# A change to a kernel

A Trainium2 kernel in raw Bass. Each change is traced through the code before it is run; then its result is given, and at the end why.

## The inputs

From the reference program:

~~~python
D_MODEL = 1024
BATCH = 1
SEQ = 256
DEPTH = 1
HEAD_DIM = 64
FOX_HEADS = 8
NSA_HEADS = 8
NSA_GROUPS = 2
NSA_HPG = NSA_HEADS // NSA_GROUPS
BRANCH_WIDTH = 512
N_BRANCH = 2
N_NSA_BRANCH = 3
ROPE_DIM = HEAD_DIM // 4
ROPE_THETA = 500000.0
Q_BLOCK = 128
CMP_LEN = 32
CMP_STRIDE = 16
CMP_HIDDEN = 2 * HEAD_DIM
SLC_LEN = 64
SLC_TOP = 16
WINDOW = 512
FORGET_BIAS_INIT = 4.0
FORCED_SCORE = 1e9
NEG_INF = -1e30
PEER_HEADS = 8
N_KEYS = 128
N_EXPERTS = N_KEYS * N_KEYS
PEER_QDIM = 256
PEER_TOPK = 16
PEER_CHUNK = 128
RMS_EPS = 1e-6
KV_WIDTH = NSA_GROUPS * HEAD_DIM
IN_SPLITS = (BRANCH_WIDTH, BRANCH_WIDTH, BRANCH_WIDTH, FOX_HEADS, BRANCH_WIDTH,
             KV_WIDTH, KV_WIDTH, KV_WIDTH, KV_WIDTH, KV_WIDTH, KV_WIDTH,
             NSA_HEADS * N_NSA_BRANCH, N_BRANCH * D_MODEL)
D_IN = sum(IN_SPLITS)
DELTA_HEAD_DIM = 128
DELTA_WIDTH = D_MODEL // 2
N_DELTA_HEADS = DELTA_WIDTH // DELTA_HEAD_DIM
SHORT_CONV = 5
CHUNK = 64
POOL_WINDOWS = (2, 4, 8, 16)
def setup_inputs(seed=0):
    out = dict(first_inputs(seed))
    for name, value in second_inputs(seed + 1).items():
        if name != "x":
            out[name + "_2"] = value
    return out
def setup_inputs(seed=0):
    import zlib
    import numpy as np
    out = dict(_drawn_inputs(seed))
    spreads = {}
    factors = {'norm_mix': 4.918,
     'fox_f_bias': 16.986,
     'nsa_cmp_pos': 7.747,
     'norm_ffn': 17.191,
     'norm_mix_w_2': 3.113,
     'head_norm_w_2': 5.809,
     'pool_scale_2': 4.03,
     'norm_ffn_w_2': 4.252,
     'norm_final_w_2': 8.081}
    for name, (base, spread) in spreads.items():
        noise = np.random.default_rng([zlib.crc32(name.encode()), seed]).standard_normal(out[name].shape)
        drawn = base * np.exp(spread * noise) if base else spread * noise
        out[name] = __import__('jax').numpy.asarray(drawn.astype(out[name].dtype))
    for name, factor in factors.items():
        out[name] = (out[name] * factor).astype(out[name].dtype)
    return out
~~~

## The kernel

This version passes the check below. Parts that the changes do not touch are left out, as marked.

~~~python
import concourse.bass as bass
from concourse import mybir
from contextlib import ExitStack
F32 = mybir.dt.float32
F32R = mybir.dt.float32r
U32 = mybir.dt.uint32
ALU = mybir.AluOpType
ACT = mybir.ActivationFunctionType
AX = mybir.AxisListType
P = 128
D = 1024
KB = D // P
S = 256
NT = S // P
HW = 1024
PW = 2048
BANK = 512
DH = 64
HEADS = 8
NCMP, CMP_LEN, CMP_STRIDE = 15, 32, 16
TOPK = 16
NKEYS = 128
NEXP, CAP = 16, 32
EPS = 1e-6
NEG = -1e30
SCALE = DH ** -0.5
RING1, RING2, RING3 = 8, 8, 16
class Link:
    def __init__(self, eng, sem, n=0):
        self.eng, self.sem, self.n = eng, sem, n
# ... lines 31 to 34 left out
class Carve:
    def __init__(self, tile):
        self.tile, self.at = tile, 0
    def __call__(self, *shape):
        n = 1
        for x in shape:
            n *= x
        part = self.tile[:, self.at:self.at + n]
        self.at += n
        names = "abcd"[:len(shape)]
        if len(shape) > 1:
            part = part.rearrange(f"p ({' '.join(names)}) -> p {' '.join(names)}", **dict(zip(names, shape)))
        return part
# ... lines 48 to 58 left out
def build_kernel(nc, A, out):
    ctx = ExitStack()
    with ctx:
        def sb(stack, name, shape, dt=F32):
            return stack.enter_context(nc.sbuf_tensor(name, shape, dt))
        stage_sems = []
        def lasting_sem(name):
            return ctx.enter_context(nc.semaphore(name))
        def sem(name):
            stage_sems.append(nc.alloc_semaphore(name))
            return stage_sems[-1]
# ... lines 70 to 74 left out
        ident = sb(ctx, "ident", [P, P])
# ... lines 76 to 78 left out
        ps = ctx.enter_context(nc.psum_tensor("ps", [P, 8, BANK], F32))
        arena = sb(ctx, "arena", [P, NKEYS * S])
# ... lines 81 to 87 left out
        ring2_sems = [lasting_sem(f"ring2_loaded{i}") for i in range(RING2)], lasting_sem("ring2_used")
        consts_loaded = sem("consts_loaded")
        chain_act, chain_dve = lasting_sem("chain_act"), lasting_sem("chain_dve")
        links = {}
        def link(eng, name, s):
            old = links.get(name)
            links[name] = Link(eng, s, old.n if old else 0)
            return links[name]
        class T:
            pass
        T.nc, T.A, T.ctx, T.sb, T.sem, T.link, T.ps = nc, A, ctx, sb, sem, link, ps
        T.chain_act, T.chain_dve = chain_act, chain_dve
        T.ident, T.h, T.gains, T.ss = ident, h, gains, ss
        T.out, T.arena = out, arena
        T.ring1_tile = ring1_tile
        T.ring1, T.ring2_sems, T.ring3_sems = ring1, ring2_sems, ring3_sems
        def stream1(g):
            return A["stream1"][g]
        T.stream1 = stream1
        def stream2(g):
            return A["stream2"][g]
        T.stream2 = stream2
        x_loaded = sem("x_loaded")
        with nc.Block() as block:
# ... lines 112 to 117 left out
            def _(act):
                act.dma_start(gains[:, :, :], A["gains"]).then_inc(consts_loaded, 16)
                act.dma_start(ident[:, :], A["ident"]).then_inc(consts_loaded, 16)
                act.wait_ge(consts_loaded, 32)
                act.wait_ge(x_loaded, 16)
        T.hT, T.conv_w, T.ab_w = hT, conv_w, ab_w
        T.ring2 = Ring([arena[:, i * PW:(i + 1) * PW] for i in range(RING2)], *ring2_sems)
        second = Carve(arena[:, RING2 * PW:])
        T.utok, T.pool_m, T.qkv = second(2, NT, 256), second(NT, 4, S), second(12, S)
        T.z = arena[:, 14 * PW:14 * PW + DHEADS * S].rearrange("p (h s) -> p h s", h=DHEADS)
        T.split_stack = ExitStack()
# ... lines 129 to 136 left out
    T.parts = r("h_parts", (2, KB, S))
    T.w_parts = r("w_parts", (2, 2, HW))
def front(T, name, gain, ring, g0, groups, small, refill, xs=None, late_gates=None):
    nc, ps, hT, h, ss = T.nc, T.ps, T.hT, T.h, T.ss
    sem = T.sem
# ... lines 142 to 148 left out
    stack = ExitStack()
# ... lines 150 to 153 left out
        for mode, pieces, dst, func in groups:
# ... lines 155 to 167 left out
    with nc.Block() as block:
# ... lines 169 to 172 left out
        def _(act):
            for t in range(NT):
                nc.scalar.activation(xs[:, t, :], h[:, t, :], ACT.Square, accum_out=ss[:, t:t + 1]).then_inc(squares_done, 1)
            act.wait_ge(mean_done, 1)
            nc.scalar.activation(ss[:, 2:4], ss[:, 2:4], ACT.Sqrt).then_inc(root_done, 1)
# ... lines 178 to 194 left out
            def body(group, p, n, i):
                mode, dst, func = group
# ... lines 197 to 203 left out
                nc.scalar.activation(dst[:, i * 4 + p, :], ps[:, n % 4, :], func).then_inc(bank_free, 1)
# ... lines 205 to 214 left out
        def _(dve):
            link = T.link(dve, "dve", T.chain_dve)
            dve.wait_ge(squares_done, NT)
            nc.vector.tensor_scalar(ss[:, 2:4], ss[:, 0:2], 1.0 / D, EPS, ALU.mult, ALU.add).then_inc(mean_done, 1)
# ... lines 219 to 298 left out
def mixer1(T):
    nc, A, ps, sem = T.nc, T.A, T.ps, T.sem
    stack = ExitStack()
    sb = lambda name, shape: T.sb(stack, name, shape)
    h, hT, ident, ring = T.h, T.hT, T.ident, T.ring1
# ... lines 304 to 320 left out
    def refill(sync):
        for g in range(RING1, G_MIXED + RING1):
            ring.issue(sync, g, T.stream1(g))
            if g == RING1:
                for dst, name in loads:
                    sync.dma_start(dst, A[name]).then_inc(mix_consts, 16)
# ... lines 327 to 385 left out
    with nc.Block() as block:
# ... lines 387 to 477 left out
        def _(dve):
            link = T.link(dve, "dve", T.chain_dve)
            nc.vector.memset(kb[:, :, :, NCMP:], 0.0).then_inc(kb_ready, 1)
            for j in range(2):
                tok = proj[:, KC + j, :].rearrange("p (a b) -> p a b", b=16)
                for lh in range(2):
                    nc.vector.tensor_tensor(
# ... lines 485 to 487 left out
                        ALU.add).then_inc(kb_ready, 1)
            nc.vector.tensor_scalar(ft[:, 0, :], ps[:, 4, 0:S], fbias[:, 0:1], None, ALU.add).then_inc(fz_ready, 1)
# ... lines 490 to 520 left out
FOX, CMP, SLC, WIN = range(4)
def attention(T, stack, proj, vtok, gates, clog, kcmp, vcmp, causal, mask_cmp, sel8,
              gate_split_high, gate_split_low, gate_unit, gate_keep, gate_keep_late):
    nc, A, ps, sem = T.nc, T.A, T.ps, T.sem
    ring = T.ring1
    yT = T.carve(2, 4, S)
    LB = 3
# ... lines 528 to 544 left out
    with nc.Block() as block:
# ... lines 546 to 554 left out
        def _(pe):
# ... lines 556 to 579 left out
            def transposes(n):
# ... lines 581 to 585 left out
                for q in range(4):
                    for b in range(blocks):
                        cols = slice(0, NCMP) if kind == CMP else slice(b * P, (b + 1) * P)
# ... lines 589 to 614 left out
        def _(dve):
            link = T.link(dve, "dve", T.chain_dve)
            def mask_max(n):
# ... lines 618 to 627 left out
                nc.vector.tensor_tensor(quad(x), sc(n)[:, :, :, 0:w],
                                        m.unsqueeze(1).unsqueeze(1).broadcast_to([P, 2, 2, w]), ALU.add).then_inc(masked, 1)
# ... lines 630 to 632 left out
            def normalise(n):
# ... lines 634 to 645 left out
                nc.vector.tensor_tensor(x, x, stat[:, n % LB, 3, :].unsqueeze(2).broadcast_to([P, 4, w]), ALU.mult).then_inc(p_ready, 1)
# ... lines 647 to 652 left out
        def _(act):
            def exps(n):
# ... lines 655 to 657 left out
                for q in range(4):
                    x = lg[:, n % LB, q, 0:w]
                    nc.scalar.activation(x, x, ACT.Exp, bias=stat[:, n % LB, 1, q:q + 1], scale=SCALE,
                                         accum_out=stat[:, n % LB, 2, q:q + 1]).then_inc(exp_done, 1)
# ... lines 662 to 689 left out
    T.yT, T.proj = yT, proj
def merge_and_peer(T):
    nc, A, ps, sem, ring = T.nc, T.A, T.ps, T.sem, T.ring1
    h, hT, ident = T.h, T.hT, T.ident
    arena, yT, proj = T.arena, T.yT, T.proj
    stack = ExitStack()
# ... lines 696 to 714 left out
    top, place = carve(2, TOPK), carve(TOPK).bitcast(U32)
# ... lines 716 to 746 left out
    uses, turn, before = {}, [], []
# ... lines 748 to 781 left out
    with nc.Block() as block:
# ... lines 783 to 996 left out
        def _(act):
# ... lines 998 to 1001 left out
            def squares(t, b):
                act.wait_ge(res_done, 2 * t + b + 1)
                cols = slice(b * BANK, (b + 1) * BANK)
                nc.scalar.activation(xs[:, t, cols], h[:, t, cols], ACT.Square,
                                     accum_out=ssq[:, 2 * t + b:2 * t + b + 1]).then_inc(squares_done, 1)
            def root(t):
                act.wait_ge(mean_done, t + 1)
                nc.scalar.activation(ssq[:, 8 + t:9 + t], ssq[:, 6 + t:7 + t], ACT.Sqrt).then_inc(root_done, 1)
# ... lines 1010 to 1044 left out
            def weights(u):
                act.wait_ge(max_ready, u + 1)
                nc.scalar.activation(expw[:, u % 3, :], top[:, u % 2, :], ACT.Exp, bias=low_max[:, u % 3, 0:1],
                                     accum_out=expsum[:, u % 3, 0:1]).then_inc(exp_done, 1)
            def second_root(t):
                act.wait_ge(fin_mean, t + 1)
                nc.scalar.activation(fss[:, t, 6:8], fss[:, t, 4:6], ACT.Sqrt).then_inc(fin_root, 1)
# ... lines 1052 to 1096 left out
            for j in range(1, QUADS):
# ... lines 1098 to 1136 left out
                if j == QUADS // NT + 2:
                    act.wait_ge(fin_h, 1)
                    nc.scalar.activation(xs2[0], h[:, 0, :], ACT.Square, accum_out=fss[:, 0, 0:1]).then_inc(fin_sq, 1)
                if j == QUADS // NT + 3:
                    act.wait_ge(fin_g, 1)
                    act.wait_ge(fin_sq, 1)
                    nc.scalar.activation(xs2[0], gained[0], ACT.Square, accum_out=fss[:, 0, 1:2]).then_inc(fin_sq, 1)
# ... lines 1144 to 1152 left out
            for b in range(2):
                cols = slice(b * BANK, (b + 1) * BANK)
                act.wait_ge(fin_h, 2 + b)
                nc.scalar.activation(xs2[1][:, cols], h[:, 1, cols], ACT.Square, accum_out=fss[:, 1, b:b + 1]).then_inc(fin_sq, 1)
                if b == 0:
                    act.wait_ge(fin_g, 2)
                    act.wait_ge(fin_sq, 3)
                    nc.scalar.activation(xs2[1][:, cols], gained[1][:, cols], ACT.Square, accum_out=fss[:, 1, 2:3]).then_inc(fin_sq, 1)
# ... lines 1161 to 1164 left out
            for n in range(F_UNITS // 2):
# ... lines 1166 to 1169 left out
                dst, func = (T.qkv[:, 2 * n:2 * n + 2, :], ACT.Copy) if n < 6 else (T.z[:, 2 * n - 12:2 * n - 10, :], ACT.Silu)
                nc.scalar.activation(dst.rearrange("p c s -> p (c s)"), ps[:, n % 4, :], func).then_inc(f_kept, 1)
        @block.vector
        def _(dve):
            link = T.link(dve, "dve", T.chain_dve)
            for c in range(4):
# ... lines 1176 to 1182 left out
                nc.vector.tensor_tensor(merged[:, 2 * c:2 * c + 2, :].rearrange("p b s -> p (b s)"),
                                        mt[:, c % 2, 0, :], mt[:, c % 2, 1, :], ALU.add).then_inc(merge_ready, 1)
            def residual(t, b):
# ... lines 1186 to 1190 left out
                nc.vector.tensor_tensor(x, x, ps[:, 4 + 2 * t + b, :], ALU.add).then_inc(res_done, 1)
            def mean(t):
# ... lines 1193 to 1195 left out
                nc.vector.scalar_tensor_tensor(ssq[:, 6 + t:7 + t], ssq[:, 2 * t + 1:2 * t + 2], 1.0 / D, ssq[:, 4 + t:5 + t],
                                               ALU.mult, ALU.add).then_inc(mean_done, 1)
            def scale(t):
                dve.wait_ge(root_done, t + 1)
                link(nc.vector.reciprocal(ssq[:, 10 + t:11 + t], ssq[:, 8 + t:9 + t]))
                for b in range(2):
                    cols = slice(b * BANK, (b + 1) * BANK)
                    nc.vector.tensor_scalar(xs[:, t, cols], h[:, t, cols], ssq[:, 10 + t:11 + t], None, ALU.mult).then_inc(scaled, 1)
# ... lines 1204 to 1254 left out
            def experts_of(u):
# ... lines 1256 to 1260 left out
                nc.vector.scalar_tensor_tensor(idx[:, u % 3, :], i12[:, 0, :], float(NKEYS), i12[:, 1, :],
                                               ALU.mult, ALU.add).then_inc(idx_ready, 1)
            def dots(i):
                j, n0, size = groups[i]
                for n in range(n0, n0 + size):
                    u, k = n // TOPK, n % TOPK
                    dve.wait_ge(landed[place_of(n)], 16 * turn[n])
                    nc.vector.tensor_tensor_reduce(slot(n)[:, 0:D], slot(n)[:, 0:D], xrow(j // (QUADS // NT)), 1.0, 0.0,
                                                   ALU.mult, ALU.add, act_in[:, u % 2, k:k + 1]).then_inc(dot_done, 1)
# ... lines 1270 to 1278 left out
            def second_scale(t):
                dve.wait_ge(fin_root, t + 1)
                nc.vector.reciprocal(fss[:, t, 8:10], fss[:, t, 6:8]).then_inc(fin_inv, 1)
                dve.wait_ge(fin_inv, t + 1)
                for b in range(2):
                    cols = slice(b * BANK, (b + 1) * BANK)
                    nc.vector.tensor_scalar(xs2[t][:, cols], gained[t][:, cols], fss[:, t, 9:10], None, ALU.mult).then_inc(fin_scaled, 1)
# ... lines 1286 to 1333 left out
            for j in range(1, QUADS):
                for n, i in enumerate(of_quad(j)):
# ... lines 1336 to 1343 left out
                    if n == 0 and j == QUADS // NT + 1:
                        dve.wait_ge(slot_free, FIRST)
                        nc.vector.tensor_tensor(h[:, 0, :], h[:, 0, :], ps[:, 4:6, :].rearrange("p b d -> p (b d)"), ALU.add).then_inc(fin_h, 1)
# ... lines 1347 to 1350 left out
                    if n == 0 and j == QUADS // NT + 4:
# ... lines 1352 to 1355 left out
                        nc.vector.scalar_tensor_tensor(fss[:, 0, 5:6], fss[:, 0, 4:5], EPS, fss[:, 0, 2:3], ALU.mult, ALU.add).then_inc(fin_mean, 1)
# ... lines 1357 to 1369 left out
            for b in range(2):
                cols = slice(b * BANK, (b + 1) * BANK)
# ... lines 1372 to 1375 left out
                nc.vector.tensor_tensor(h[:, 1, cols], h[:, 1, cols], ps[:, 6 + b, :], ALU.add).then_inc(fin_h, 1)
                dve.wait_ge(fin_h, 2 + b)
                nc.vector.tensor_tensor(gained[1][:, cols], h[:, 1, cols], gain[:, cols], ALU.mult).then_inc(fin_g, 1)
# ... lines 1379 to 1388 left out
            nc.vector.scalar_tensor_tensor(fss[:, 1, 5:6], fss[:, 1, 3:4], 1.0 / D, fss[:, 1, 2:3], ALU.mult, ALU.add).then_inc(fin_mean, 1)
# ... lines 1390 to 1397 left out
class ExpertRing:
# ... lines 1399 to 1401 left out
    def piece(self, i):
        place = i % RING3
        if place < RING2:
            place = (place + G2_EXP) % RING2
# ... lines 1406 to 1408 left out
DHEADS, DK, CH = 4, 128, 64
NU = NT * 2 * DHEADS
# ... lines 1411 to 1414 left out
def second_block(T):
    nc, A, ps, sem = T.nc, T.A, T.ps, T.sem
    h, hT, ident = T.h, T.hT, T.ident
    ring = T.ring2
    high = T.arena[:, RING2 * PW:]
    T.expert_ring = ExpertRing(T.arena, *T.ring3_sems)
    stack = ExitStack()
    sb = lambda name, *shape: T.sb(stack, name, [P, *shape])
# ... lines 1423 to 1428 left out
    oT = more(KB, S)
# ... lines 1430 to 1432 left out
    ones = sb("ones", P)
# ... lines 1434 to 1436 left out
    head_norm = sb("head_norm", 1)
# ... lines 1438 to 1446 left out
    T.low = T.sb(stack, "low", [P, 4 * PW])
# ... lines 1448 to 1460 left out
    pool_ps, pool_sb, pool2_ps, g_in, g_exp, al_exp, a_in = (sem(f"pl_{n}") for n in ("ps", "sb", "ps2", "g_in", "g_exp", "al_exp", "a_in"))
    with nc.Block() as block:
        @block.sync
        def _(sync):
            for dst, name in loads:
                sync.dma_start(dst, A[name]).then_inc(c2, 16)
        @block.scalar
        def _(act):
# ... lines 1469 to 1481 left out
            for i in range(2):
                act.wait_ge(ss_sb, i + 1)
                nc.scalar.activation(rs[:, 8 * i:8 * i + 8], rs[:, 8 * i:8 * i + 8], ACT.Sqrt, scale=(float(DK), 1.0)[i]).then_inc(root, 1)
# ... lines 1485 to 1504 left out
        def _(dve):
# ... lines 1506 to 1524 left out
            nc.vector.tensor_tensor(abr[:, 0, :, :, :], abr[:, 0, :, :, :], dtb, ALU.add).then_inc(g_in, 1)
# ... lines 1526 to 1533 left out
            for i in range(2):
                dve.wait_ge(ss_ps, i + 1)
                nc.vector.tensor_scalar(rs[:, eight(i)], ps[:, (7, 0)[i], eight(i)], EPS, None, ALU.add).then_inc(ss_sb, 1)
            for i in range(2):
                dve.wait_ge(root, i + 1)
                link(nc.vector.reciprocal(rs[:, eight(i)], rs[:, eight(i)]))
                nc.vector.tensor_tensor(diag[:, eight(i), :], ident[:, :].unsqueeze(1).broadcast_to([P, 8, P]),
                                        rs[:, eight(i)].unsqueeze(2).broadcast_to([P, 8, P]), ALU.mult).then_inc(diag_ready, 1)
# ... lines 1542 to 1614 left out
def delta(T, stack, z, oT, masks, inc, inc_own, decay_mask, eye_own, same_chunk, ones, head_norm, tok2, qkT, beta, g_):
    nc, A, ps, sem = T.nc, T.A, T.ps, T.sem
    h, ident, ring = T.h, T.ident, T.ring2
    low_c = Carve(T.low[:, :])
    high_c = Carve(T.arena[:, RING2 * PW:])
    kb_, vb, kdec, qdec = (low_c(NU, P) for _ in range(4))
    by_unit = lambda: high_c(2, NT, DHEADS, CH)
    at, qkm, x_, xT = (by_unit() for _ in range(4))
# ... lines 1623 to 1625 left out
    g_src, b_src = src(2, NT, DHEADS, CH), src(2, NT, DHEADS, CH)
    scal = T.sb(stack, "scal", [P, 6, NU])
    egl = T.sb(stack, "egl", [P, NT, 2, 2, DHEADS])
    grp = lambda x, b: x[:, 4 * b:4 * b + 4, :]
    own = lambda x, b: x[:, b % 2, b // 2, :, :]
    bank4 = lambda b: ps[:, b, :].rearrange("p (h c) -> p h c", h=DHEADS)
    bank_own = lambda b: ps[:, b, 0:DHEADS * CH].rearrange("p (h c) -> p h c", h=DHEADS)
    halves = [slice(0, CH), slice(CH, P)]
# ... lines 1634 to 1639 left out
    with nc.Block() as block:
        @block.vector
        def _(dve):
            link = T.link(dve, "dve", T.chain_dve)
            full = [P, NT, DHEADS, CH]
            for d in range(2):
                nc.vector.tensor_tensor(g_src[:, d, :, :, :], g_[:, :, d, :].unsqueeze(3).broadcast_to(full),
                                        inc_own[:, d, :].unsqueeze(1).unsqueeze(1).broadcast_to(full), ALU.mult).then_inc(src_ready, 1)
# ... lines 1648 to 1650 left out
            for d in range(2):
                nc.vector.tensor_tensor(b_src[:, d, :, :, :], beta[:, :, d, :].unsqueeze(3).broadcast_to(full),
                                        eye_own[:, :].unsqueeze(1).unsqueeze(1).broadcast_to(full), ALU.mult).then_inc(src_ready, 1)
            cum = scal[:, 0, :].rearrange("p (t d h) -> p t d h", t=NT, d=2)
            for d in range(2):
                dve.wait_ge(row_ps, d + 1)
                link(nc.vector.tensor_tensor(qkm[:, d, :, :, :], ps[:, 4 + d, :].rearrange("p (t h c) -> p t h c", t=NT, h=DHEADS),
                                             cum[:, :, d, :].unsqueeze(3).broadcast_to(full), ALU.subtract))
                rows = qkm[:, d, :, :, :].rearrange("p t h c -> p (t h) c")
                nc.vector.scalar_tensor_tensor(rows, rows, 0.0, decay_mask[:, d, :].unsqueeze(1).broadcast_to([P, NT * DHEADS, CH]),
                                               ALU.min, ALU.add).then_inc(d2_in, 1)
            for d in range(2):
                dve.wait_ge(d2_ready, d + 1)
                dve.wait_ge(brow_ps, d + 1)
                link(nc.vector.tensor_tensor(side(at, d), side(qkm, d), ps[:, 6 + d, :], ALU.mult))
            dve.wait_ge(kq_ps, 1)
            pairs = ps[:, 4:6, :].rearrange("p t (h a c) -> p t h a c", h=DHEADS, a=2)
            for d in range(2):
                for t in range(NT):
                    nc.vector.tensor_tensor(at[:, d, t, :, :], at[:, d, t, :, :], pairs[:, t, :, 1, :], ALU.mult)
                    nc.vector.tensor_tensor(qkm[:, d, t, :, :], qkm[:, d, t, :, :], pairs[:, t, :, 0, :], ALU.mult)
# ... lines 1672 to 1674 left out
        def _(pool):
            pool.wait_ge(eg_ready, 4)
            for d in range(2):
                for t in range(NT):
                    col = 63 if d == 0 else 0
                    ends = eg[:, :, d, t, :].rearrange("p c (h s) -> p c h s", h=DHEADS)[:, :, :, col]
                    last = nc.gpsimd.tensor_copy(egl[:, t, d, :, :], ends)
            last.then_inc(egl_ready, 1)
            for b in range(4):
                rows = eg[:, :, b % 2, b // 2, :].rearrange("p c (h s) -> p h c s", h=DHEADS)
                cols = slice((b // 2) * P, (b // 2 + 1) * P)
                nc.gpsimd.tensor_tensor(grp(qdec, b).rearrange("p h (c s) -> p h c s", c=2),
                                        qkT[:, 0, :, cols].rearrange("p h (c s) -> p h c s", c=2), rows, ALU.mult)
        @block.scalar
        def _(act):
            for d in range(2):
                act.wait_ge(d2_in, d + 1)
                nc.scalar.activation(side(qkm, d), side(qkm, d), ACT.Exp).then_inc(d2_ready, 1)
# ... lines 1693 to 1700 left out
        def _(pe):
# ... lines 1702 to 1709 left out
            for d in range(2):
                for ch, rows in enumerate(halves):
                    nc.tensor.matmul(ps[:, 2 * ch + d, :], ones[rows, :], side(g_src, d)[rows], start=True, stop=True).then_inc(row_ps, 1)
# ... lines 1713 to 1717 left out
            for t in range(NT):
                for hd in range(DHEADS):
                    for ch, rows in enumerate(halves):
                        cols = slice(t * P + ch * CH, t * P + (ch + 1) * CH)
                        last = nc.tensor.matmul(ps[rows, 4 + t, hd * P:(hd + 1) * P].rearrange("p (a c) -> p a c", a=2), qkT[:, 1, hd, cols],
                                                qkT[:, 0:2, hd, cols], start=True, stop=True)
            last.then_inc(kq_ps, 1)
    spare = T.arena[:, RING2 * PW + 8192 + 1024:]
    low_tri, low_p = (spare[:, 512 * i:512 * (i + 1)].rearrange("p (a h c) -> p a h c", a=2, h=DHEADS) for i in range(2))
# ... lines 1727 to 1731 left out
    with nc.Block() as block:
        @block.gpsimd
        def _(pool):
            for n in range(STEPS):
# ... lines 1736 to 1740 left out
                nc.gpsimd.tensor_tensor(alt(n), own(at, b), masks[:, b % 2, lev, :].unsqueeze(1).broadcast_to([P, 4, CH]),
                                        ALU.mult).then_inc(alt_ready, 1)
                if 12 <= n < 16:
                    g = n - 12
                    nc.gpsimd.tensor_tensor(grp(kdec, g), tok2[:, 0, g // 2, :, :],
                                            scal[:, 2, 4 * g:4 * g + 4].unsqueeze(2).broadcast_to([P, 4, P]), ALU.mult)
        @block.tensor
        def _(pe):
            def inner(n):
# ... lines 1750 to 1758 left out
                for q in range(4):
                    for rows in halves:
                        rhs = own(x_, b)[rows, q, :] if lev else eye_own[rows, :]
                        last = nc.tensor.matmul(ps[rows, n % 2, q * CH:(q + 1) * CH], alt(n)[rows, q, :], rhs, start=True, stop=True)
                last.then_inc(p_ps, 1)
            def outer(n):
# ... lines 1765 to 1770 left out
                for q in range(4 if lev < LEVELS - 1 else 0):
                    for rows in halves:
                        last = nc.tensor.matmul(ps[rows, 2 + 2 * (n % 2), q * CH:(q + 1) * CH], own(xT, b)[rows, q, :], pb(n)[rows, q, :],
                                                start=True, stop=True)
                for q in range(4):
                    for rows in halves:
                        last = nc.tensor.matmul(ps[rows, 3 + 2 * (n % 2), q * CH:(q + 1) * CH], pb(n)[rows, q, :], own(xT, b)[rows, q, :],
                                                start=True, stop=True)
                last.then_inc(xx_ps, 1)
            inner(0)
            for n in range(STEPS):
                if n + 1 < STEPS:
                    inner(n + 1)
                outer(n)
        @block.scalar
        def _(act):
            for n in range(4, STEPS):
                act.wait_ge(p_ps, n + 1)
                if n >= 6:
                    act.wait_ge(xx_ps, n - 5)
                nc.scalar.activation(pb(n), bank_own(n % 2), ACT.Copy).then_inc(p_sb, 1)
        @block.vector
        def _(dve):
            eye = eye_own[:, :].unsqueeze(1).broadcast_to([P, 4, CH])
            for n in range(STEPS):
                lev, b = n // 4, n % 4
                if lev == 0:
                    dve.wait_ge(p_ps, n + 1)
                    nc.vector.tensor_tensor(own(x_, b), eye, bank_own(n % 2), ALU.subtract).then_inc(x_done, 1)
                    dve.wait_ge(alt_ready, n + 1)
                    nc.vector.tensor_tensor(own(xT, b), eye, alt(n), ALU.subtract).then_inc(x_done, 1)
                else:
                    dve.wait_ge(xx_ps, n - 3)
                    dve.wait_ge(x_done, xs_after(n - 4))
                    if lev < LEVELS - 1:
                        nc.vector.tensor_tensor(own(x_, b), own(x_, b), bank_own(2 + 2 * (n % 2)), ALU.subtract).then_inc(x_done, 1)
                    nc.vector.tensor_tensor(own(xT, b), own(xT, b), bank_own(3 + 2 * (n % 2)), ALU.subtract).then_inc(x_done, 1)
                if 8 <= n < 16:
                    g = n % 4
                    dst, src, by = ((kb_, tok2[:, 0], scal[:, 3, :]), (vb, tok2[:, 1], all_units(beta)))[n // 4 - 2]
                    nc.vector.tensor_tensor(grp(dst, g), src[:, g // 2, :, :],
                                            by[:, 4 * g:4 * g + 4].unsqueeze(2).broadcast_to([P, 4, P]), ALU.mult)
    later = Carve(T.arena[:, RING2 * PW + eg_at:])
    wT, u_ = later(NU, P), later(NU, P)
# ... lines 1815 to 1826 stand in the diff
        t, lo = c // 2, CH * (c % 2)
        return c, (2 * t + d) * 4, slice(lo, lo + CH), t, c % 2
    with nc.Block() as block:
        @block.tensor
        def _(pe):
            for b in range(4):
                for q in range(4):
                    u = 4 * b + q
                    for ch, rows in enumerate(halves):
                        last = nc.tensor.matmul(ps[:, 3 * (b % 2) + ch, q * CH:(q + 1) * CH], kb_[rows, u, :], own(xT, b)[rows, q, :],
                                                start=True, stop=True)
                last.then_inc(wu_ps, 1)
                for q in range(4):
                    u = 4 * b + q
                    for rows in halves:
                        last = nc.tensor.matmul(ps[rows, 3 * (b % 2) + 2, q * P:(q + 1) * P], own(xT, b)[rows, q, :], vb[rows, u, :],
                                                start=True, stop=True)
                last.then_inc(wu_ps, 1)
                if b >= 1:
                    pe.wait_ge(w_sb, b)
                    pe.wait_ge(u_sb, b)
            pe.wait_ge(w_sb, 4)
# ... lines 1849 to 1861 stand in the diff
                    for d in range(2):
                        c, u0, cols, t, half = place(st, d)
                        pe.wait_ge(s_sb, 2 * (st - 1) + d + 1)
                        for q in range(4):
                            last = nc.tensor.matmul(ps[cols, 2 + d, q * P:(q + 1) * P], wT[:, u0 + q, cols], state[st][:, d, q, :],
                                                    start=True, stop=True)
                        last.then_inc(v_ps, 1)
                    outputs(st - 1, 1)
                for d in range(2 if st < 3 else 0):
                    c, u0, cols, t, half = place(st, d)
                    pe.wait_ge(v_sb, 2 * st + d + 1)
                    for q in range(4):
                        last = nc.tensor.matmul(ps[:, 6 + d, q * P:(q + 1) * P], kdec[cols, u0 + q, :], vnew[st % 2][cols, d, q, :],
                                                start=True, stop=True)
                    last.then_inc(s_ps, 1)
                pe.wait_ge(v_sb, 2 * st + 1)
# ... lines 1878 to 1893 stand in the diff
            for b in range(4):
# ... lines 1895 to 1900 stand in the diff
                    if st:
                        dve.wait_ge(v_ps, n - 1)
                        if st >= 2:
                            dve.wait_ge(o_ps, n - 3)
                        nc.vector.tensor_tensor(vnew[st % 2][cols, d, :, :], u_[cols, u0:u0 + 4, :], bank4(2 + d)[cols],
# ... lines 1906 to 1911 stand in the diff
                    dve.wait_ge(s_ps, n + 1)
                    if st == 0:
                        nc.vector.tensor_copy(state[1][:, d, :, :], bank4(6 + d)).then_inc(s_sb, 1)
                    else:
                        dve.wait_ge(s_sb, n - 1)
                        for q in range(4):
# ... lines 1918 to 1952 stand in the diff
        def _(sync):
            for i in range(RING2):
                sync.wait_ge(ring.used, G2_EXP - RING2 + i + 1)
                sync.dma_start(T.expert_ring.piece(i), A["experts_in"][0, i // KB, i % KB]).then_inc(T.expert_ring.loaded[i], 16)
        @block.tensor
        def _(pe):
            for c in range(4):
                ring.arrived(pe, G2_OUT + c)
                w = ring.piece(G2_OUT + c).rearrange("p (k c) -> p k c", k=KB)
                for t in range(NT):
                    for k in range(KB):
                        last = nc.tensor.matmul(ps[:, c, t * S:(t + 1) * S], oT[:, k, t * P:(t + 1) * P], w[:, k, :],
                                                start=(k == 0), stop=(k == KB - 1))
                last.then_inc(ring.used, 1)
        @block.vector
        def _(dve):
            for c in range(4):
                dve.wait_ge(ring.used, G2_OUT + c + 1)
                x = h[:, :, 256 * c:256 * (c + 1)]
                nc.vector.tensor_tensor(x, x, ps[:, c, :].rearrange("p (t c) -> p t c", t=NT), ALU.add).then_inc(res2, 1)
    stack.close()
    experts(T)
def experts(T):
    nc, A, ps, sem = T.nc, T.A, T.ps, T.sem
    h, hT, ident, ring = T.h, T.hT, T.ident, T.expert_ring
    expert_stack = ExitStack()
    low2 = T.sb(expert_stack, "low2", [P, 3 * PW])
    low_c, over_xs, over_hT = Carve(low2), Carve(low2), Carve(hT[:, :, :].rearrange("p k s -> p (k s)"))
    xs = low_c(NT, D)
    xg = low_c(KB, NEXP * CAP)
    r_tile = lambda name, *shape: expert_stack.enter_context(nc.sbuf_tensor(name, [P, *shape], F32R))
    onehot = r_tile("onehot", NT, NEXP * CAP)
    xs_parts = r_tile("xs_parts", 2, NT, D)
    yb, sg, hh = over_xs(D), over_xs(BANK), over_xs(BANK)
    hidT = over_hT(4, P)
    stack = ExitStack()
    sb = lambda name, *shape: T.sb(stack, name, [P, *shape])
    router_w, ones, iota_s, tokid = sb("router_w", KB, NEXP), sb("ones2", P), sb("iota_s", S), sb("tokid", NT)
    probs, st = sb("probs", NT, NEXP), sb("st", 3, NT)
    pT = T.sb(stack, "probsT", [NEXP, 2, S])
    gate, place, place_f = T.sb(stack, "gate", [NEXP, CAP]), T.sb(stack, "place2", [NEXP, CAP], U32), T.sb(stack, "place_f", [NEXP, CAP])
    rep = T.sb(stack, "rep", [NEXP, 2, 4, CAP])
    diag = T.sb(stack, "diag", [NEXP, NEXP, CAP])
    cols = sb("cols", 2, NEXP)
    xe = sb("xe", KB, CAP)
    og = sb("og", S)
    loads = [(router_w[:, :, :], "router_w"), (ones[:, :], "ones"), (iota_s[:, :], "iota_s"), (tokid[:, :], "tokid")]
    c3 = sem("expert_consts")
    def refill(sync):
        for dst, name in loads:
            sync.dma_start(dst, A[name]).then_inc(c3, 16)
        for i in range(RING2, RING3):
# ... lines 2005 to 2016 left out
    with nc.Block() as block:
        @block.vector
        def _(dve):
            link = T.link(dve, "dve", T.chain_dve)
            lgt = ps[:, 4, 0:NT * NEXP].rearrange("p (t e) -> p t e", t=NT)
            link(nc.vector.reduce_max(st[:, 0, :], lgt, AX.X))
            nc.vector.tensor_tensor(probs[:, :, :], lgt, st[:, 0, :].unsqueeze(2).broadcast_to([P, NT, NEXP]), ALU.subtract).then_inc(ex_sub, 1)
            dve.wait_ge(ex_exp, 1)
            link(nc.vector.reduce_sum(st[:, 1, :], probs[:, :, :], AX.X))
            link(nc.vector.reciprocal(st[:, 2, :], st[:, 1, :]))
            nc.vector.tensor_tensor(probs[:, :, :], probs[:, :, :], st[:, 2, :].unsqueeze(2).broadcast_to([P, NT, NEXP]), ALU.mult).then_inc(ex_p, 1)
# ... lines 2028 to 2030 left out
            for r in range(CAP // 8):
                eight = slice(8 * r, 8 * r + 8)
                cur, nxt = pT[:, r % 2, :], pT[:, 1 - r % 2, :]
                link(nc.vector.max(gate[:, eight], cur))
                link(nc.vector.max_index(place[:, eight], gate[:, eight], cur))
                if r < CAP // 8 - 1:
                    link(nc.vector.match_replace(nxt, gate[:, eight], cur, -1.0))
            link(nc.vector.tensor_copy(place_f[:, :], place[:, :]))
            nc.vector.tensor_copy(rep[:, 0, :, :], place_f[:, :].unsqueeze(1).broadcast_to([NEXP, 4, CAP]))
            nc.vector.tensor_copy(rep[:, 1, :, :], gate[:, :].unsqueeze(1).broadcast_to([NEXP, 4, CAP]))
            nc.vector.tensor_tensor(diag[:, :, :], place_f[:, :].unsqueeze(1).broadcast_to([NEXP, NEXP, CAP]),
                                    ident[0:NEXP, 0:NEXP].unsqueeze(2).broadcast_to([NEXP, NEXP, CAP]), ALU.mult).then_inc(rep_ready, 1)
            dve.wait_ge(cols_ps, 1)
            nc.vector.tensor_copy(cols[:, :, :], ps[:, 6, 0:2 * NEXP].rearrange("p (a e) -> p a e", a=2))
# ... lines 2045 to 2062 left out
        def _(pe):
            pe.wait_ge(ex_p, 1)
            for t in range(NT):
                last = nc.tensor.transpose(ps[0:NEXP, 5, t * P:(t + 1) * P], probs[:, t, :], ident[:, :])
            last.then_inc(pt_ps, 1)
            pe.wait_ge(rep_ready, 1)
            for a in range(2):
                last = nc.tensor.transpose(ps[:, 6, a * NEXP:(a + 1) * NEXP], rep[:, a, :, :].rearrange("p c s -> p (c s)"), ident[0:NEXP, 0:NEXP])
            last.then_inc(cols_ps, 1)
            nc.tensor.matmul(ps[:, 7, :], ones[0:NEXP, :], diag[:, :, :].rearrange("p e s -> p (e s)"), start=True, stop=True).then_inc(bc_ps, 1)
# ... lines 2073 to 2091 left out
    with nc.Block() as block:
# ... lines 2093 to 2111 left out
        def _(pe):
            def expert(pair, odd, opening=False, closing=False):
# ... lines 2114 to 2124 left out
                for i in range(4):
                    last = nc.tensor.transpose(ps[:, 4, i * P:(i + 1) * P], hh[:, i * P:(i + 1) * P], ident[:, :])
# ... lines 2127 to 2156 left out
        def _(act):
# ... lines 2158 to 2166 left out
            for half in range(2):
                for t in range(NT):
                    cols_h = slice(half * BANK, (half + 1) * BANK)
                    act.wait_ge(h_ready, 2 * half + t + 1)
                    nc.scalar.activation(junk, h[:, t, cols_h], ACT.Square,
                                         accum_out=ssq[:, 2 * half + t:2 * half + t + 1]).then_inc(o_squares, 1)
                    act.wait_ge(o_squares, 2 * half + t + 1)
            act.wait_ge(o_mean, 1)
            nc.scalar.activation(ss[:, 2:4], ss[:, 2:4], ACT.Sqrt).then_inc(o_root, 1)
# ... lines 2176 to 2179 left out
        def _(dve):
# ... lines 2181 to 2192 left out
            for half in range(2):
                for t in range(NT):
                    cols_h = slice(half * BANK, (half + 1) * BANK)
                    dve.wait_ge(out_ps, 2 * half + t + 1)
                    nc.vector.tensor_tensor(h[:, t, cols_h], h[:, t, cols_h], ps[:, 2 * t + half, :], ALU.add).then_inc(h_ready, 1)
            dve.wait_ge(o_squares, 4)
            link(nc.vector.tensor_tensor(ss[:, 0:2], ssq[:, 0:2], ssq[:, 2:4], ALU.add))
            nc.vector.tensor_scalar(ss[:, 2:4], ss[:, 0:2], 1.0 / D, EPS, ALU.mult, ALU.add).then_inc(o_mean, 1)
            dve.wait_ge(o_root, 1)
            nc.vector.reciprocal(ss[:, 2:4], ss[:, 2:4]).then_inc(o_recip, 1)
# ... lines 2203 to 2214 left out
def host_arrays(inputs):
# ... lines 2216 to 2225 left out
    cols = lambda g: g.reshape(KB, P).T
# ... lines 2227 to 2314 left out
        return np.stack([cos, sin], axis=1)
# ... lines 2316 to 2346 left out
~~~

## The check

Each version is built for the chip and then run in the instruction-level simulator with its race detector on. The run must end, and the outputs must be finite and agree with the reference within bounds. A version can fail by a data race, a semaphore race, a deadlock, NaN or inf, wrong values, a read of memory that it has not written, or a refusal by the build. The simulator fills memory that was never written with NaN and refuses most reads of bytes that still belong to an earlier tile. The race detector takes semaphore waits and drains, with what follows from them, as order. Queue order serves between TensorE's matmuls and transposes, except in the row-tile case below; on another engine it does not order a compute instruction's write after an earlier compute instruction's read, whatever the distance. It also counts as data races, when nothing orders them, two engines on one PSUM bank and 32-partition quadrant, reads included; two matmuls from different row tiles of one tiling mode into one bank and quadrant; and two Pool instructions in which different Q7 cores both read or both write the same 16 partitions, the cores being counted from each operand's start partition. A wait on an engine's compute instruction covers its earlier compute instructions. Most reads of SBUF or PSUM bytes last written under another tensor's name are refused, padding included.

## Change 1, to the kernel above

~~~diff
--- before.py
+++ after.py
@@ -1815,12 +1815,10 @@
     by_side = lambda x: x.rearrange("p (d q) c -> p d q c", d=2)
     vnew = [tok2[:, 0, :, :, :], by_side(kb_[:, 8:16, :])]
     state = [None, tok2[:, 1, :, :, :], by_side(vb[:, 0:8, :]), by_side(vb[:, 8:16, :])]
-    od = Carve(T.arena[:, RING2 * PW + 8192:])(2, DHEADS, S)
-    wu_ps, w_sb, u_sb, v_ps, v_sb, s_ps, s_sb, o_ps, o_sb, o_sum, on_sq, on_ps, on_ms, on_rt, on_r, o_ready = (sem(f"scan_{n}") for n in (
-        "wu_ps", "w_sb", "u_sb", "v_ps", "v_sb", "s_ps", "s_sb", "o_ps", "o_sb", "o_sum", "on_sq", "on_ps", "on_ms", "on_rt", "on_r", "o_ready"))
-    on_diag, on_bc = sem("scan_on_diag"), sem("scan_on_bc")
-    orn = T.sb(stack, "orn", [P, 8])
-    odiag = kb_[:, 0:8, :]
+    od = Carve(T.arena[:, RING2 * PW + 8192:])(2, NT, DHEADS, P)
+    wu_ps, w_sb, u_sb, v_ps, v_sb, s_ps, s_sb, o_ps, o_sb, o_sum, on_sq, on_ms, on_rt, on_r, on_ps, o_ready = (sem(f"scan_{n}") for n in (
+        "wu_ps", "w_sb", "u_sb", "v_ps", "v_sb", "s_ps", "s_sb", "o_ps", "o_sb", "o_sum", "on_sq", "on_ms", "on_rt", "on_r", "on_ps", "o_ready"))
+    orn, warm = T.sb(stack, "orn", [P, NT, DHEADS]), T.sb(stack, "warm", [P, 1])
     steps = [(st, d) for st in range(4) for d in range(2)]
     def place(st, d):
         c = st if d == 0 else 3 - st
@@ -1849,13 +1847,15 @@
             def outputs(st, d):
                 c, u0, cols, t, half = place(st, d)
                 n = 2 * st + d
-                if n >= 2:
+                if 2 <= n < 6:
                     pe.wait_ge(o_sb, n - 1)
+                elif n >= 6:
+                    pe.wait_ge(o_sum, n - 5)
                 for q in range(4):
-                    dst = ps[:, 4 + d, q * CH:(q + 1) * CH]
+                    dst = ps[cols, 4 + d, q * P:(q + 1) * P]
                     if st:
-                        nc.tensor.matmul(dst, state[st][:, d, q, :], qdec[:, u0 + q, cols], start=True, stop=False)
-                    last = nc.tensor.matmul(dst, vnew[st % 2][cols, d, q, :], qkm[cols, d, t, q, :], start=(st == 0), stop=True)
+                        nc.tensor.matmul(dst, qdec[:, u0 + q, cols], state[st][:, d, q, :], start=True, stop=False)
+                    last = nc.tensor.matmul(dst, qkm[cols, d, t, q, :], vnew[st % 2][cols, d, q, :], start=(st == 0), stop=True)
                 last.then_inc(o_ps, 1)
             for st in range(4):
                 if st:
@@ -1878,16 +1878,11 @@
                 outputs(st, 0)
             pe.wait_ge(v_sb, 8)
             outputs(3, 1)
-            pe.wait_ge(on_sq, 1)
-            for hd in range(DHEADS):
-                for t in range(NT):
-                    last = nc.tensor.matmul(ps[:, 0, hd * NT + t:hd * NT + t + 1], od[:, 1, hd, t * P:(t + 1) * P], ones[:, 0:1],
-                                            start=True, stop=True)
-            last.then_inc(on_ps, 1)
-            for b in range(2):
-                pe.wait_ge(on_diag, b + 1)
-                nc.tensor.matmul(ps[:, 2 + b, :], ones[:, :], odiag[:, 4 * b:4 * b + 4, :].rearrange("p a c -> p (a c)"),
-                                 start=True, stop=True).then_inc(on_bc, 1)
+            for n, t in enumerate((1, 0)):
+                pe.wait_ge(on_r, n + 1)
+                for hd in range(DHEADS):
+                    last = nc.tensor.transpose(ps[:, t, hd * P:(hd + 1) * P], od[:, 0, t, hd, :], ident[:, :])
+                last.then_inc(on_ps, 1)
         @block.vector
         def _(dve):
             link = T.link(dve, "dve", T.chain_dve)
@@ -1895,6 +1890,11 @@
                 dve.wait_ge(wu_ps, 2 * b + 2)
                 nc.vector.tensor_copy(grp(u_, b), bank4(3 * (b % 2) + 2)).then_inc(u_sb, 1)
             dve.wait_ge(u_sb, 4)
+            def add_sides(st, d):
+                c, u0, cols, t, half = place(st, d)
+                dve.wait_ge(o_ps, 2 * st + d + 1)
+                dve.wait_ge(o_sb, 4)
+                nc.vector.tensor_tensor(od[cols, 0, t, :, :], od[cols, 1 - d, t, :, :], bank4(4 + d)[cols], ALU.add).then_inc(o_sum, 1)
             for st in range(4):
                 both = [(2 * st + d, d, *place(st, d)) for d in range(2)]
                 for n, d, c, u0, cols, t, half in both:
@@ -1906,6 +1906,8 @@
                                                 ALU.subtract).then_inc(v_sb, 1)
                     else:
                         nc.vector.tensor_copy(vnew[0][cols, d, :, :], u_[cols, u0:u0 + 4, :]).then_inc(v_sb, 1)
+                if st == 3:
+                    add_sides(2, 1)
                 for n, d, c, u0, cols, t, half in both:
                     if st == 3:
                         continue
@@ -1918,35 +1920,40 @@
                             last = nc.vector.scalar_tensor_tensor(state[st + 1][:, d, q, :], state[st][:, d, q, :],
                                                                   egl[:, t, d, half, q:q + 1], bank4(6 + d)[:, q, :], ALU.mult, ALU.add)
                         last.then_inc(s_sb, 1)
-            dve.wait_ge(o_sb, 8)
-            o, sqd = od[:, 0, :, :], od[:, 1, :, :]
-            link(nc.vector.tensor_tensor(o, o, sqd, ALU.add))
-            nc.vector.tensor_tensor(sqd, o, o, ALU.mult).then_inc(on_sq, 1)
-            dve.wait_ge(on_ps, 1)
-            nc.vector.tensor_scalar(orn[:, :], ps[:, 0, 0:8], 1.0 / DK, EPS, ALU.mult, ALU.add).then_inc(on_ms, 1)
-            link(nc.vector.scalar_tensor_tensor(o, o, head_norm[:, 0:1], z[:, :, :], ALU.mult, ALU.mult))
+                if st == 2:
+                    add_sides(2, 0)
+            add_sides(3, 0)
+            add_sides(3, 1)
+            link(nc.vector.tensor_tensor(od[:, 1, 0, :, :], od[:, 0, 0, :, :], od[:, 0, 0, :, :], ALU.mult))
+            link(nc.vector.reduce_sum(orn[:, 0, :], od[:, 1, 0, :, :], AX.X))
+            dve.wait_ge(on_sq, 1)
+            nc.vector.tensor_scalar(orn[:, :, :], orn[:, :, :], 1.0 / DK, EPS, ALU.mult, ALU.add).then_inc(on_ms, 1)
             dve.wait_ge(on_rt, 1)
-            link(nc.vector.reciprocal(orn[:, :], orn[:, :]))
-            for b in range(2):
-                nc.vector.tensor_tensor(odiag[:, 4 * b:4 * b + 4, :], ident[:, :].unsqueeze(1).broadcast_to([P, 4, P]),
-                                        orn[:, 4 * b:4 * b + 4].unsqueeze(2).broadcast_to([P, 4, P]), ALU.mult).then_inc(on_diag, 1)
-            for b in range(2):
-                dve.wait_ge(on_bc, b + 1)
-                nc.vector.tensor_tensor(oT[:, 2 * b:2 * b + 2, :], o[:, 2 * b:2 * b + 2, :], ps[:, 2 + b, :].rearrange("p (a s) -> p a s", a=2),
-                                        ALU.mult).then_inc(o_ready, 1)
+            link(nc.vector.reciprocal(orn[:, :, :], orn[:, :, :]))
+            for t in (1, 0):
+                nc.vector.tensor_tensor(od[:, 0, t, :, :], od[:, 0, t, :, :], orn[:, t, :].unsqueeze(2).broadcast_to([P, DHEADS, P]),
+                                        ALU.mult).then_inc(on_r, 1)
+            for n, t in enumerate((1, 0)):
+                dve.wait_ge(on_ps, n + 1)
+                cols = slice(t * P, (t + 1) * P)
+                nc.vector.scalar_tensor_tensor(oT[:, 0:4, cols], bank4(t), head_norm[:, 0:1], z[:, :, cols], ALU.mult, ALU.mult).then_inc(o_ready, 1)
         @block.scalar
         def _(act):
             for b in range(4):
                 act.wait_ge(wu_ps, 2 * b + 1)
                 both = ps[:, 3 * (b % 2):3 * (b % 2) + 2, 0:DHEADS * CH].rearrange("p a (h c) -> p h a c", h=DHEADS)
                 nc.scalar.activation(grp(wT, b).rearrange("p h (a c) -> p h a c", a=2), both, ACT.Copy).then_inc(w_sb, 1)
-            for n, (st, d) in enumerate(steps):
+            nc.scalar.activation(warm[:, :], ones[:, 0:1], ACT.Sqrt)
+            for n, (st, d) in enumerate(steps[:4]):
                 c, u0, cols, t, half = place(st, d)
                 act.wait_ge(o_ps, n + 1)
-                nc.scalar.activation(od[:, d, :, c * CH:(c + 1) * CH], ps[:, 4 + d, 0:S].rearrange("p (h s) -> p h s", h=4),
-                                     ACT.Copy).then_inc(o_sb, 1)
+                nc.scalar.activation(od[cols, d, t, :, :], bank4(4 + d)[cols], ACT.Copy).then_inc(o_sb, 1)
+            act.wait_ge(o_sum, 3)
+            for hd in range(DHEADS):
+                last = nc.scalar.activation(od[:, 1, 1, hd, :], od[:, 0, 1, hd, :], ACT.Square, accum_out=orn[:, 1, hd:hd + 1])
+            last.then_inc(on_sq, 1)
             act.wait_ge(on_ms, 1)
-            nc.scalar.activation(orn[:, :], orn[:, :], ACT.Sqrt).then_inc(on_rt, 1)
+            nc.scalar.activation(orn[:, :, :], orn[:, :, :], ACT.Sqrt).then_inc(on_rt, 1)
     res2 = sem("res2")
     with nc.Block() as block:
         @block.sync
~~~

### Trace

1. Hunks in order.
   - Setup: `od` becomes (2, NT, DHEADS, P). `odiag`, `on_diag` and `on_bc` go. `orn` becomes [P, NT, DHEADS], and `warm` is new.
   - PE `outputs`: swapped operands, destination `ps[cols, 4 + d, q * P:...]`, new waits on `o_sum` from n = 6.
   - PE tail: the ones matmuls are replaced by transposes of `od[:, 0, t, hd, :]` into banks 1 and 0.
   - DVE: `add_sides` defined; called for (2,0) at the end of st 2, (2,1) inside st 3, then (3,0) and (3,1).
   - DVE tail: square and reduce of t = 0, mean, reciprocal, scale, and a final product into `oT`.
   - ACT: a `warm` Sqrt, only `steps[:4]` copied, four Squares of t = 1 with accumulator outputs, and Sqrt over all of `orn`.

2. Sizes. The old `od` held 2·4·256 = 2048 elements per partition; the new one holds 2·2·4·128 = 2048 at the same place. `orn` stays at 8 words and `warm` adds one. Space is not an issue.

3. Indices from `place`.
   - For d = 0 the chunks are 0, 1, 2, 3: (t0, 0:64), (t0, 64:128), (t1, 0:64), (t1, 64:128).
   - For d = 1 they are 3, 2, 1, 0: (t1, 64:128), (t1, 0:64), (t0, 64:128), (t0, 0:64).

4. Does the swapped matmul give the same numbers?
   - `qdec[:, u0 + q, cols]` is K = 128, M = 64, and `state[st][:, d, q, :]` is K = 128, N = 128. The output is 64 partitions by 128 columns.
   - The second takes `qkm[cols, d, t, q, :]` (K = 64, M = 64) and `vnew[...]` (64 by 128). The sum over j of qkm[j, s]·v[j, dv] is the transpose of the old result.
   - One q spans 128 words and four fill the 2 KiB bank. Each q's group ends before the next `start=True` clears the bits, so no partial sum is lost.
   - Row tiles 0:64 and 64:128 write quadrants 0-1 and 2-3 respectively, since output partitions and contraction rows are the same `cols`. No row-tile clash.

5. Bank reuse. Output order on PE is n = 0, 1, ..., 7.
   - n = 2 waits `o_sb` ≥ 1 and n = 5 waits `o_sb` ≥ 4, each being the ACT copy of n−2. ACT increments exactly four times.
   - n = 6 waits `o_sum` ≥ 1, the (2,0) add that reads bank 4. n = 7 waits `o_sum` ≥ 2, the (2,1) add that reads bank 5. Both match the DVE call order.

6. Could these waits form a cycle?
   - At st 2 DVE makes v_sb 5 and 6, then the state updates, then waits `o_ps` ≥ 5. PE issues the state matmuls, waits `v_sb` ≥ 5 and runs `outputs(2, 0)`, which needs only `o_sb` ≥ 3.
   - At st 3 DVE produces v_sb 7 and 8 before waiting `o_ps` ≥ 6. PE reaches `outputs(2, 1)` after the v matmuls, with `o_sb` ≥ 4.
   - After that (3,0) and (3,1) have their sums. No cycle appears.

7. Data of `add_sides`, which writes `od[cols, 0, t]` from `od[cols, 1 - d, t]` plus the bank.
   - (2,0) reads od[0:64, 1, 1], ACT's n = 3.
   - (2,1) reads od[64:128, 0, 0], n = 2.
   - (3,0) reads od[64:128, 1, 1], n = 1.
   - (3,1) reads od[0:64, 0, 0], n = 0.
   - All are covered by `dve.wait_ge(o_sb, 4)`. Both t of side 0 end complete, with no unwritten bytes.

8. Does ACT's Square read finished data? `act.wait_ge(o_sum, 3)` covers (2,0), (2,1) and (3,0), so t = 1 is whole. It overwrites od[:, 1, 1], whose readers were (2,0) and (3,0), also covered.

9. DVE's square of t = 0 needs the same question. The consecutive lines are:
   - `add_sides(3, 0)`, then `add_sides(3, 1)`, whose last instruction is `tensor_tensor(od[cols, 0, t, :, :], ...).then_inc(o_sum, 1)` with t = 0, cols 0:64. It brings `o_sum` to 4.
   - `link(nc.vector.tensor_tensor(od[:, 1, 0, :, :], od[:, 0, 0, :, :], od[:, 0, 0, :, :], ALU.mult))`.

   The second reads od[0:64, 0, 0], exactly the bytes the first is writing. Both waits inside `add_sides` stand before its write. The body of `Link` is left out, but the instruction is an argument and is issued before `link` is called; the other uses also place it on the producer. It is therefore read as ordering later work after the square.

10. Is there another order for that pair? `o_sum` has waits for 1, 2 (PE) and 3 (ACT) only; nobody waits for 4. The removed `dve.wait_ge(o_sb, 8)` stood at this point and has no counterpart. The Trainium skill's VectorE page says the DRAIN does not make a same-engine read-after-write safe, and reports a tail read stale when two DVE operations have no semaphore between them. The write by (2,1) to od[64:128, 0, 0] is also unwaited on DVE: the `o_ps` ≥ 7 wait before (3,0) does not imply it, though `o_ps` ≥ 8 does, because n = 7 waited `o_sum` ≥ 2. The (3,1) write has nothing of the kind. This is an unordered write and read.

11. Remaining DVE tail. The square is linked before `reduce_sum`, and that is linked before `tensor_scalar`. `on_sq` ≥ 1 covers ACT's four accumulator columns. `on_rt` orders the Sqrt before the reciprocal, which is linked. The in-place scale of t = 1 follows `on_sq`, so ACT's reads are done.

12. Transposes. `on_r` ≥ 1 is t = 1 into bank 1; ≥ 2 is t = 0 into bank 0. Earlier readers of those banks were ACT's wT copies, closed by `pe.wait_ge(w_sb, 4)`. DVE reads after `on_ps` ≥ n + 1. Shapes are [P, 4, 128] for `bank4(t)`, `z[:, :, cols]` and `oT[:, 0:4, cols]`. Only one tensor input comes from PSUM.

13. ACT `warm` reads `ones` and writes a tile nobody reads, harmlessly. ACT's copies and DVE's adds on banks 4 and 5 are separated by `o_sb` ≥ 4.

14. Weighing: arithmetic, counts and bank use hold. The one fault is the read of od[0:64, 0, 0] right behind `add_sides(3, 1)` with no wait on `o_sum` reaching 4. It is present on every schedule, and the race detector does not take VectorE queue order as order. The forecast is a data race on SBUF.

Verdict before the run: it fails with a data race (chance of passing: 5 in 100).

### Result

The version failed with a data race.

~~~text
RaceCondition: Single-core race (core 0)
READ(arena) without proper synchronization with prior op WRITE(arena) which is DVE instruction #1438, but this READ is only synchronized with DVE instructions through #1436.
Prior Instruction I-9406 : DVE TensorTensor wait:S[scan_o_sb]>=4 out=[dt.float32@arena_set+24576:[[32768, 64], [1, 512]]] in=[dt.float32@arena_set+24576:[[32768, 64], [1, 512]], dt.float32@ps_set+2560:[[4096, 64], [1, 512]]] op=AluOpType.add  update:S[scan_o_sum]++1
Current Instruction I-9407 : DVE TensorTensor out=[dt.float32@arena_set+25600:[[32768, 128], [1, 512]]] in=[dt.float32@arena_set+24576:[[32768, 128], [1, 512]], dt.float32@arena_set+24576:[[32768, 128], [1, 512]]] op=AluOpType.mult  update:S[chain_dve]++1
~~~

## Trying a fix

Steps 9 and 10 found it. I-9406 is `add_sides(3, 1)`, DVE #1438, adding from `ps` into `arena`; I-9407 is the linked square, whose read is synchronized only through #1436. The square needs a wait for the fourth `o_sum` increment before it.

~~~diff
--- before.py
+++ after.py
@@ -1925,4 +1925,5 @@
             add_sides(3, 0)
             add_sides(3, 1)
+            dve.wait_ge(o_sum, 4)
             link(nc.vector.tensor_tensor(od[:, 1, 0, :, :], od[:, 0, 0, :, :], od[:, 0, 0, :, :], ALU.mult))
             link(nc.vector.reduce_sum(orn[:, 0, :], od[:, 1, 0, :, :], AX.X))
~~~

The four `add_sides` calls bring `o_sum` to exactly 4, and the wait covers the earlier adds too, so the square and both later in-place scales read finished data. All four increments are issued before the wait, and their own waits need only `o_ps` and `o_sb`, so no deadlock arises. The remaining tail carries links or semaphores. A second race hidden behind the first, resting on a left-out line, is the main risk. Chance of passing: 90 in 100.

The patched version passed the check.

The pass confirms that the wait for the fourth `o_sum` increment orders the square behind the add; the patched version was not run on a chip. The patch cures the fault: it adds only order that the read needs, and gives up no part of the change. The second race named as a risk did not show. No other printed place needs the same mend.

## Why change 1 failed

A read on VectorE of bytes that an earlier VectorE instruction wrote needs a drain, or a wait that covers that write, directly or through what follows from other waits; by the check's rules and the skill's VectorE page, queue order is not enough. Before the change ACT wrote all of `od`, and `dve.wait_ge(o_sb, 8)` ordered DVE's first read. Chip harm is not settled: the page's stale cases are `[P,1]` scalars and an immediately read tail; here two 512-element streams run in the same order.

The trace in hindsight. The forecast before the run was right. Steps 9 and 10 decided it and hold: the bytes `od[0:64, 0, 0]`, and "nobody waits for 4".

Recounted against the code: the 2048 elements of `od`, the chunk map, the PE waits (`o_sb` 1 to 4 for n = 2 to 5, `o_sum` 1 and 2 for n = 6 and 7), and the producers n = 3, 2, 1, 0 of the four adds.

Step 9 read the left-out body of `Link` as putting the increment on the square itself. The message's `update:S[chain_dve]++1` on that instruction bears it out.

To carry over. When a tail is rewritten so that the last Vector write now feeds the next Vector read, check that a drain or a wait orders the read behind that write; the wait may count the write's own increment, that of a later compute instruction of the engine, or one that follows from these. Waits placed before the write, and a link on the reader, do not order it.
